# A change to a kernel

A Trainium2 kernel in raw Bass. Each change is traced through the code before it is run; then its result is given, and at the end why.

## The inputs

From the reference program:

~~~python
D_MODEL = 1024
BATCH = 1
SEQ = 1024
DEPTH = 1
DEC_BATCH = 8
DEC_SEQ = 8
PAST_LEN = 8192
PAGE_SIZE = 128
D_LRU = D_MODEL // 2
LRU_HEADS = 8
LRU_HD = D_LRU // LRU_HEADS
LRU_CONV = 4
LRU_C = 8.0
D_SC = D_MODEL // 4
SC_CONV = 3
MEM_HEADS = 4
MEM_HD = (D_MODEL // 4) // MEM_HEADS
D_MEM = MEM_HEADS * MEM_HD
N_MEM = 256
D_MIX = D_LRU + D_SC + D_MEM
D_IN = 2 * D_LRU + 3 * D_SC + D_MEM
PEER_HEADS = 8
N_KEYS = 128
N_EXPERTS = N_KEYS * N_KEYS
PEER_DK = 256
PEER_TOPK = 16
PEER_BLOCK = 128
LN_EPS = 1e-5
RMS_EPS = 1e-6
DEEPNORM_ALPHA = (2.0 * DEPTH) ** 0.25
DEEPNORM_BETA = (8.0 * DEPTH) ** -0.25
kernel_name = 'hymba_rglru_shortconv_peer_step'
~~~

The reference program's inputs, by name, type and shape:

~~~text
x_prompt: float32 [1, 1024, 1024]
x_sample: float32 [8, 8, 1024]
mem_prompt: float32 [1, 256, 1024]
cache_mem_k: float32 [1, 8, 256, 4, 64]
cache_mem_v: float32 [1, 8, 256, 4, 64]
state_lru_conv: float32 [1, 8, 3, 512]
state_lru_h: float32 [1, 8, 512]
state_sc_conv: float32 [1, 8, 2, 256]
w_in: float32 [1, 1024, 2048]
lru_conv_w: float32 [1, 4, 512]
lru_conv_b: float32 [1, 512]
w_rg_a: float32 [1, 8, 64, 64]
b_rg_a: float32 [1, 512]
w_rg_x: float32 [1, 8, 64, 64]
b_rg_x: float32 [1, 512]
lru_lambda: float32 [1, 512]
sc_conv_w: float32 [1, 3, 256]
w_mem_kv: float32 [1, 1024, 512]
g_lru: float32 [1, 512]
g_sc: float32 [1, 256]
g_mem: float32 [1, 256]
w_out: float32 [1, 1024, 1024]
ln1_g: float32 [1, 1024]
ln1_b: float32 [1, 1024]
peer_wq: float32 [1, 1024, 2048]
peer_keys: float32 [1, 8, 2, 128, 128]
peer_u: float32 [1, 16384, 1024]
peer_v: float32 [1, 16384, 1024]
ln2_g: float32 [1, 1024]
ln2_b: float32 [1, 1024]
~~~

## The kernel

This version passes the check below. Parts that the changes do not touch are left out, as marked.

~~~python
import numpy as np
import concourse.bass as bass
from concourse import mybir
F32 = mybir.dt.float32
U32 = mybir.dt.uint32
ALU = mybir.AluOpType
ACT = mybir.ActivationFunctionType
AX = mybir.AxisListType
P = 128
D = 1024
KD = D // P
SEQ, SB, SS = 1024, 8, 8
NS = SB * SS
NT = SEQ + NS
NTD = NT + NS
BLOCKS = [(0, 384), (384, 384), (768, 320)]
LASTP = SEQ - 768
D_LRU, D_SC, D_MEM = 512, 256, 256
CL, CS, CM = D_LRU // P, D_SC // P, D_MEM // P
HD, MH, NM = 64, 4, 256
MC = NM // P
LRU_CONV, SC_CONV = 4, 3
PH, DK, NK, TOPK = 8, 128, 128, 16
SIDES = 2 * PH
SLOTS = PH * TOPK
TILES = SEQ // P
GRP = TOPK
RING = 8
DIAGS = 4
ALPHA = 2.0 ** 0.25
LN_EPS, RMS_EPS = 1e-5, 1e-6
LRU_C = 8.0
LOW = -3.0e38
PARAMS = [("conv_w", LRU_CONV * CL), ("conv_b", CL), ("b_a", CL), ("b_x", CL), ("lam", CL),
          ("sc_w", SC_CONV * CS), ("g", CL + CS + CM), ("h0", CL * SB)]
PCOL, NPAR = {}, 0
# ... lines 37 to 39 left out
STATES = [("conv_p", CL * 3), ("h_p", CL), ("sc_p", CS * 2), ("conv_s", CL * SB * 3), ("h_s", CL * SB),
          ("sc_s", CS * SB * 2)]
SCOL, NST = {}, 0
# ... lines 43 to 46 left out
    def __init__(self, arena, at):
        self.arena, self.at = arena, at
    def take(self, cols):
        a = self.arena[:, self.at:self.at + cols]
        self.at += cols
        return a
class Chain:
    def __init__(self, eng, sem):
        self.eng, self.sem, self.n = eng, sem, 0
    def did(self, ins):
        ins.then_inc(self.sem, 1)
        self.n += 1
        return self.n
    def wait(self):
        self.eng.wait_ge(self.sem, self.n)
    def link(self, ins):
        self.did(ins)
        self.wait()
    def restart(self):
        self.eng.sem_clear(self.sem)
        self.n = 0
def build(nc, A, O):
    ctx = []
    def sem(name):
        s = nc.semaphore(name)
        ctx.append(s)
        return s.__enter__()
    def sb(name, shape, dt=F32):
        t = nc.sbuf_tensor(name, shape, dt)
        ctx.append(t)
        return t.__enter__()
    ARENA = 50432
# ... lines 79 to 86 left out
    wq = w.take(SIDES * KD * DK)
# ... lines 88 to 116 left out
    keysT = c.take(SIDES * NK)
# ... lines 118 to 121 left out
    wst = [c.take(KD * DK) for _ in range(2)]
    x1c = c.take(D)
    x1n = c.take(D)
    x1Tn = c.take(D).rearrange("p (k t) -> p k t", k=KD)
    junk = [c.take(D) for _ in range(2)]
    diag = [c.take(P) for _ in range(DIAGS)]
    qTs = [c.take(P) for _ in range(2)]
    cand = [c.take(TOPK * TOPK) for _ in range(2)]
    onehot = c.take(TOPK * TOPK)
    sk1, sk2 = c.take(NK), c.take(NK)
    yout = c.take(D)
    assert max(x.at for x in (r, a, b, c, n)) <= ARENA, [x.at for x in (r, a, b, c, n)]
    consts = sb("consts", [P, 3 * P + TOPK])
    ident, fold, ones = (consts[:, i * P:(i + 1) * P] for i in range(3))
    iota16 = consts[:, 3 * P:3 * P + TOPK]
# ... lines 137 to 143 left out
    eps = sb("eps", [P, 2])
    bst = sb("bst", [P, 12])
    mv = sb("mv", [P, 4])
# ... lines 147 to 149 left out
    top = sb("top", [P, TOPK])
# ... lines 151 to 153 left out
    eu = sb("eu", [P, TOPK], U32)
    idx_w = sb("idx_w", [P, 2 * SLOTS], U32)
    sc_n = sb("sc_n", [P, SLOTS])
    ga_c = sb("ga_c", [P, SLOTS])
    ex = sb("ex", [P, SLOTS])
    den = sb("den", [P, 2 * PH])
# ... lines 160 to 163 left out
    pt = nc.psum_tensor("ps", [P, 8 * 512], F32)
    ctx.append(pt)
    ps = pt.__enter__()
    bank = [ps[:, i * 512:(i + 1) * 512] for i in range(8)]
    ld = {k: sem("ld_" + k) for k in ("consts", "par", "cvst", "scst", "wrg", "memT", "wkv", "ln", "ckT", "cv",
                                      "wout", "wq", "keys", "x1T", "x1")}
    ld_xT = [sem(f"ld_xT{i}") for i in range(3)]
    ld_win = [sem(f"ld_win{i}") for i in range(4)]
    ld_xt = [sem(f"ld_xt{i}") for i in range(2)]
    st_kv, st_state, st_y = sem("st_kv"), sem("st_state"), sem("st_y")
# ... lines 174 to 188 left out
    w_staged, w_used, qt_mm, qt_cp, sk_mm, sk_used = (sem("w_staged"), sem("w_used"), sem("qt_mm"), sem("qt_cp"),
                                                      sem("sk_mm"), sem("sk_used"))
    g_exp_in, g_exp, idx_ready = sem("g_exp_in"), sem("g_exp"), sem("idx_ready")
    gath = [sem(f"gath{i}") for i in range(RING)]
    dots, gelus, diags, used, y_mm, y_free, x1c_free, x1c_ready = (
        sem("dots"), sem("gelus"), sem("diags"), sem("used"), sem("y_mm"), sem("y_free"), sem("x1c_free"),
        sem("x1c_ready"))
    yo_ready, yo_free, v2_done, sd2_done = sem("yo_ready"), sem("yo_free"), sem("v2_done"), sem("sd2_done")
    def pcol(name, i):
        return par[:, PCOL[name] + i:PCOL[name] + i + 1]
    UNITS = [("lru", i, [i, CL + i]) for i in range(CL)] + \
            [("sc", i, [2 * CL + i, 2 * CL + CS + i, 2 * CL + 2 * CS + i]) for i in range(CS)] + \
            [("q", 0, [2 * CL + 3 * CS, 2 * CL + 3 * CS + 1])]
    MORDER = [mm for _, _, ms in UNITS for mm in ms]
    JOB0 = [3 * sum(len(x[2]) for x in UNITS[:k]) for k in range(len(UNITS) + 1)]
    NU = len(UNITS)
    AT = TILES + 1
    NL = TILES + 1
    def seg(buf, halo):
        return buf[:, 0:halo + SEQ], buf[:, halo + SEQ:].rearrange("p (s t) -> p s t", s=SB)
    xlp, xls = seg(xl, 3)
    cxp, cxs = seg(cx, 2)
    def tok(buf):
        return buf[:, 0:SEQ], buf[:, SEQ:NT].rearrange("p (s t) -> p s t", s=SB)
    block = nc.Block()
    ctx.append(block)
    block = block.__enter__()
    @block.sync
    def _(sp):
        def load(name, dst, src):
            sp.dma_start(dst, src).then_inc(ld[name] if isinstance(name, str) else name, 16)
        load("consts", consts[:, :], A["consts"])
        load("par", par[:, :], A["par"])
# ... lines 222 to 251 left out
        for t in range(NL):
            sp.wait_ge(x1_done, t + 1)
            sp.dma_start(O["x1"][t * P:(t + 1) * P, :], x1o[t % 2]).then_inc(st_x1[t % 2], 16)
            if t + 2 < NL:
                load(ld_xt[t % 2], xt[t % 2], A["x_tok"][t + 2])
            sp.wait_ge(xt_cp, t + 1)
            sp.dma_start(O["x1T"][t * P:(t + 1) * P, :], x1To[t % 2]).then_inc(st_x1T[t % 2], 16)
        for i in range(2):
            cnt = len(range(i, NL, 2))
            sp.wait_ge(st_x1[i], 16 * cnt)
            sp.wait_ge(st_x1T[i], 16 * cnt)
        def x1T_of(row):
            return O["x1T"][bass.ds(row, P), :].rearrange("p (k t) -> p k t", k=KD)
        load("x1T", x1Tn, x1T_of(0))
        load("x1", x1n, O["x1"][0:P, :])
        sp.wait_ge(st_state, 16)
        sp.nop().then_inc(yo_free, 1)
        with sp.Fori(0, TILES) as tau:
            sp.wait_ge(qt_mm, (tau + 1) * SIDES + 2)
            load("x1T", x1Tn, x1T_of((tau + 1) * P))
            sp.wait_ge(x1c_ready, tau + 1)
            load("x1", x1n, O["x1"][bass.ds((tau + 1) * P, P), :])
            sp.wait_ge(yo_ready, tau + 1)
            sp.dma_start(O["y"][bass.ds(tau * P, P), :], yout).then_inc(st_y, 16)
            sp.wait_ge(st_y, 16 * (tau + 1))
            sp.nop().then_inc(yo_free, 1)
        sp.wait_ge(yo_ready, TILES + 1)
        sp.dma_start(O["y"][TILES * P:, :], yout).then_inc(st_y, 16)
        sp.wait_ge(st_y, 16 * (TILES + 1))
    @block.gpsimd
    def _(pool):
        def turn(turn_no):
            first = turn_no * GRP
            for half in range(2):
                pool.wait_ge(idx_ready, 2 * turn_no + half + 1)
                pool.sem_inc(turned, 1)
                for i in range(RING):
                    s = half * RING + i
                    pool.wait_ge(used, first + s + 1)
                    pool.sem_inc(turned, 1)
                    pool.indirect_dma_start(
                        out=ring[i], out_offset=None, in_=A["uv"],
                        in_offset=bass.IndirectOffsetOnAxis(ap=ibuf[half][:, i:i + 1], axis=0)).then_inc(gath[i], 16)
        with pool.Fori(0, TILES) as tau:
            with pool.Fori(0, PH) as h:
                turn(tau * PH + h)
        with pool.Fori(0, PH // 2) as h:
            turn(h + TILES * PH)
    @block.tensor
    def _(pe):
        mm = nc.tensor.matmul
        pe.wait_ge(ld["consts"], 16)
        pe.wait_ge(ld["memT"], 16)
        pe.wait_ge(ld["wkv"], 16)
        for c_ in range(MC):
            for k in range(KD):
# ... lines 308 to 330 left out
        def gates(c_):
            if c_ == 0:
                pe.wait_ge(ld["wrg"], 16)
            pe.wait_ge(conv_done, c_ + 1)
            for bi, (t0, tn) in enumerate(BLOCKS):
                for g in range(2):
                    job = (c_ * 3 + bi) * 2 + g
                    if job >= 2:
                        pe.wait_ge(gate_ev, job - 1)
                    mm(bank[3 + g][:, 0:tn], wrg_v[:, c_, g, :], xc[c_ % 2][:, t0:t0 + tn], start=True, stop=True)\
                        .then_inc(gate_mm, 1)
        def sumsq(k, first, last_, group):
            pe.wait_ge(sq_done, k + 1)
            if first and group:
                pe.wait_ge(rms_root, group)
            for bi, (t0, tn) in enumerate(BLOCKS):
                l_ = mm(bank[5 + bi][:, 0:tn], ones, sq[:, t0:t0 + tn], start=first, stop=last_)
            l_.then_inc(rms_mm, 1)
# ... lines 349 to 355 left out
        def transposes(t, heads):
            pe.wait_ge(s_norm, t + 1)
            if t >= 1:
                pe.wait_ge(t_copied, t)
            for j in range(heads * MC):
                last = nc.tensor.transpose(ps[:, 1024 + j * P:1024 + (j + 1) * P], prob[t % 2][:, j * P:(j + 1) * P],
                                           ident)
            last.then_inc(t_mm, 1)
        def scores(t):
            if t == 0:
                pe.wait_ge(evac_done, JOB0[NU])
            if t >= 1:
                pe.wait_ge(s_exp, t)
            for h in range(MH):
                lo = HD * (h % 2)
                j = (h % 2) * 2 + h // 2
                last = mm(ps[:, j * NM:(j + 1) * NM], qT[lo:lo + HD, h // 2, t * P:(t + 1) * P],
                          kT[lo:lo + HD, h // 2, :], start=True, stop=True)
            last.then_inc(s_mm, 1)
        def values(t):
            pe.wait_ge(t_copied, t + 1)
            if t >= 1:
                pe.wait_ge(ym_done, t)
            pv = probT[t % 2].rearrange("p (h c t) -> p h c t", h=MH, c=MC)
            for h in range(MH):
                lo = HD * (h % 2)
                for c_ in range(MC):
                    last = mm(bank[4][lo:lo + HD, (h // 2) * P:(h // 2) * P + P],
                              kv_v[:, c_, D_MEM + h * HD:D_MEM + (h + 1) * HD], pv[:, (h % 2) * 2 + h // 2, c_, :],
                              start=c_ == 0, stop=c_ == MC - 1)
            last.then_inc(pv_mm, 1)
# ... lines 387 to 428 left out
        def turn_x1(t):
            pe.wait_ge(x1_done, t + 1)
            if t >= 1:
                pe.wait_ge(xt_cp, t)
            for k in range(KD):
                last = nc.tensor.transpose(ps[:, 2048 + k * P:2048 + (k + 1) * P], x1o[t % 2][:, k * P:(k + 1) * P],
                                           ident)
            last.then_inc(xt_mm, 1)
# ... lines 437 to 446 left out
            if t >= 1:
                turn_x1(t - 1)
        turn_x1(NL - 1)
        def query(side, piece, tile):
            if side == 0:
                pe.wait_ge(ld["x1T"], 16 * (tile + 1))
            pe.wait_ge(w_staged, piece + 1)
            pe.wait_ge(qt_cp, piece + 1)
            for k in range(KD):
                last = mm(bank[2][:, 0:P], wst[side][:, k * P:(k + 1) * P], x1Tn[:, k, :], start=k == 0,
                          stop=k == KD - 1)
            last.then_inc(qt_mm, 1)
        def keyscore(side, piece, col):
            pe.wait_ge(qt_cp, piece + 2)
            pe.wait_ge(sk_used, piece + 1)
            mm(bank[3][:, 0:NK], qTs[side], keysT[:, bass.ds(col, NK)], start=True, stop=True).then_inc(sk_mm, 1)
        def turn(turn_no, tile=None, h=None):
            first = turn_no * GRP
            for s in range(GRP):
                pe.wait_ge(diags, first + s + 2)
                pe.wait_ge(gath[s % RING], turn_no * (16 * GRP // RING) + 16 * (s // RING + 1))
                v = ring[s % RING][:, D:2 * D]
                for hf in range(2):
                    last = mm(bank[hf], diag[s % DIAGS], v[:, hf * 512:(hf + 1) * 512], start=False, stop=False)
                last.then_inc(used, 1)
                if tile is None:
                    continue
                if s in (4, 10):
                    query(int(s == 10), tile * SIDES + h * 2 + int(s == 10), tile)
                if s in (8, 14):
                    keyscore(int(s == 14), tile * SIDES + h * 2 + int(s == 14), h * (2 * NK) + int(s == 14) * NK)
        def open_y(tile):
            pe.wait_ge(y_free, tile + 1)
            for hf in range(2):
                mm(bank[hf], zero[:, :], ln[:, hf * 512:(hf + 1) * 512], start=True, stop=False)
        def close_y():
            for hf in range(2):
                last = mm(bank[hf], zero[:, :], ln[:, hf * 512:(hf + 1) * 512], start=False, stop=True)
            last.then_inc(y_mm, 1)
        pe.wait_ge(pe_zero, 1)
        pe.wait_ge(ld["keys"], 16)
        pe.wait_ge(ld["ln"], 16)
        pe.nop().then_inc(qt_mm, 2)
        pe.nop().then_inc(sk_mm, 2)
        pe.wait_ge(ld["x1T"], 16)
        pe.nop().then_inc(used, RING)
        with pe.Fori(0, PH) as h:
            query(0, h * 2, 0)
            keyscore(0, h * 2, h * (2 * NK))
            query(1, h * 2 + 1, 0)
            keyscore(1, h * 2 + 1, h * (2 * NK) + NK)
        with pe.Fori(0, TILES) as tau:
            open_y(tau)
            with pe.Fori(0, PH) as h:
                turn(tau * PH + h, tau + 1, h)
            close_y()
        open_y(TILES)
        with pe.Fori(0, PH // 2) as h:
            turn(h + TILES * PH)
        close_y()
    @block.scalar
    def _(act):
        A_ = nc.scalar.activation
        act.wait_ge(prep_done, 1)
        A_(hb[:, CL:2 * CL], hb[:, 0:CL], ACT.Exp).then_inc(uexp_done, 1)
        def evac(k):
            kind, c_, ms = UNITS[k]
# ... lines 514 to 538 left out
        def square(k, src):
            if k >= 1:
                act.wait_ge(rms_mm, k)
            A_(sq, src, ACT.Square).then_inc(sq_done, 1)
# ... lines 543 to 555 left out
        def rms(group, width):
            done = (CL, CL + CS, CL + CS + CM)[group]
            act.wait_ge(rms_mm, done)
            for bi, (t0, tn) in enumerate(BLOCKS):
                last = A_(rmsb[:, t0:t0 + tn], bank[5 + bi][:, 0:tn], ACT.Sqrt, scale=1.0 / width, bias=eps[:, 0:1])
            last.then_inc(rms_root, 1)
# ... lines 562 to 578 left out
        def attend(t, heads, base):
            act.wait_ge(s_max, t + 1)
            if t >= 2:
                act.wait_ge(t_mm, t - 1)
            for h in range(heads):
                last = A_(prob[t % 2][:, h * NM:(h + 1) * NM], ps[:, base + h * NM:base + (h + 1) * NM], ACT.Exp,
                          scale=HD ** -0.5, bias=small[:, (t % 2) * 16 + 4 + h:(t % 2) * 16 + 5 + h],
                          accum_out=small[:, (t % 2) * 16 + 8 + h:(t % 2) * 16 + 9 + h])
            last.then_inc(s_exp, 1)
        def copyT(t, heads):
            act.wait_ge(t_mm, t + 1)
            if t >= 2:
                act.wait_ge(pv_mm, t - 1)
            A_(probT[t % 2][:, 0:heads * NM], ps[:, 1024:1024 + heads * NM], ACT.Copy).then_inc(t_copied, 1)
# ... lines 593 to 606 left out
        def dev(t):
            act.wait_ge(var_done, t + 1)
            A_(mv[:, 2:3], mv[:, 1:2], ACT.Sqrt, bias=eps[:, 1:2]).then_inc(sd_done, 1)
        def copy_x1T(t):
            act.wait_ge(xt_mm, t + 1)
            if t >= 2:
                act.wait_ge(st_x1T[t % 2], 16 * (t // 2))
            A_(x1To[t % 2], ps[:, 2048:2048 + D], ACT.Copy).then_inc(xt_cp, 1)
        for t in range(NL):
            dev(t)
            if t >= 1:
                copy_x1T(t - 1)
        copy_x1T(NL - 1)
        def stage(side, piece, h):
            act.wait_ge(qt_mm, piece + 1)
            A_(wst[side], wq[:, bass.ds(h * (2 * KD * DK) + side * (KD * DK), KD * DK)], ACT.Copy)\
                .then_inc(w_staged, 1)
        def copy_q(side, piece):
            act.wait_ge(qt_mm, piece + 3)
            act.wait_ge(sk_mm, piece + 1)
            A_(qTs[side], bank[2][:, 0:P], ACT.Copy).then_inc(qt_cp, 1)
        act.wait_ge(ld["wq"], 16)
        act.wait_ge(ld["x1"], 16)
        act.nop().then_inc(qt_cp, 1)
        def turn(turn_no, piece=None, h=None):
            first = turn_no * GRP
            for s in range(GRP):
                act.wait_ge(dots, first + s + 1)
                if s == 0:
                    act.wait_ge(diags, first + 1)
                A_(gel[:, s:s + 1], acts[:, s:s + 1], ACT.Gelu).then_inc(gelus, 1)
                if piece is not None:
                    if s in (1, 8):
                        stage(int(s == 8), piece + int(s == 8), h)
                    if s in (7, 13):
                        copy_q(int(s == 13), piece + int(s == 13))
        def gates_exp(tile):
            act.wait_ge(g_exp_in, tile + 1)
            A_(ex[:, :], ex[:, :], ACT.Exp).then_inc(g_exp, 1)
        def next_x1(tile):
            act.wait_ge(ld["x1"], 16 * (tile + 1))
            act.wait_ge(x1c_free, tile + 1)
            A_(x1c, x1n, ACT.Copy).then_inc(x1c_ready, 1)
        def dev2(tile):
            act.wait_ge(v2_done, tile + 1)
            A_(mv[:, 2:3], mv[:, 1:2], ACT.Sqrt, bias=eps[:, 1:2]).then_inc(sd2_done, 1)
        with act.Fori(0, PH) as h:
            for side in range(2):
                stage(side, h * 2 + side, h)
                copy_q(side, h * 2 + side)
        gates_exp(0)
        next_x1(0)
        with act.Fori(0, TILES) as tau:
            with act.Fori(0, PH) as h:
                turn(tau * PH + h, (tau + 1) * SIDES + h * 2, h)
            gates_exp(tau + 1)
            next_x1(tau + 1)
            dev2(tau)
        with act.Fori(0, PH // 2) as h:
            turn(h + TILES * PH)
        dev2(TILES)
    @block.vector
    def _(dve):
        V = nc.vector
        chain = Chain(dve, dve_c)
        link, did = chain.link, chain.did
        did(V.memset(eps[:, 0:1], RMS_EPS))
        did(V.memset(eps[:, 1:2], LN_EPS))
        V.memset(zero[:, :], 0.0).then_inc(pe_zero, 1)
        chain.wait()
        dve.wait_ge(ld["par"], 16)
        lam = par[:, PCOL["lam"]:PCOL["lam"] + CL]
        H = [hb[:, i * CL:(i + 1) * CL] for i in range(8)]
# ... lines 680 to 699 left out
        def save(name, width, c_, src, n_):
            dst = st[:, SCOL[name] + c_ * width:SCOL[name] + (c_ + 1) * width]
            if n_:
                dst = dst.rearrange("p (s t) -> p s t", s=SB)
            return V.tensor_copy(dst, src)
# ... lines 705 to 717 left out
        def conv(k):
            c_ = k
            did(V.tensor_copy(xls[:, :, 0:3], cvst[:, c_ * SB * 3:(c_ + 1) * SB * 3].rearrange("p (s t) -> p s t", s=SB)))
            chain.wait()
            dve.wait_ge(evac_done, JOB0[k] + 3)
            did(save("conv_p", 3, c_, xlp[:, SEQ:SEQ + 3], 0))
            did(save("conv_s", SB * 3, c_, xls[:, :, SS:SS + 3], 1))
            if k >= 2:
                dve.wait_ge(y_done, k - 1)
                dve.wait_ge(gate_mm, (k - 1) * 6)
            taps(xc[c_ % 2], xl, 3, "conv_w", c_, pcol("conv_b", c_))
            dve.nop().then_inc(conv_done, 1)
# ... lines 730 to 768 left out
        def norm(group, lo, hi):
            dve.wait_ge(rms_root, group + 1)
            link(V.reciprocal(rmsb, rmsb))
            for k in range(lo, hi):
                did(V.scalar_tensor_tensor(yT[:, k, 0:NT], yT[:, k, 0:NT], pcol("g", k), rmsb, ALU.mult, ALU.mult))
            chain.wait()
            dve.nop().then_inc(rms_done, 1)
# ... lines 776 to 785 left out
        def biases(t, heads, base):
            o = (t % 2) * 16
            dve.wait_ge(s_mm, t + 1)
            if t >= 2:
                dve.wait_ge(s_norm, t - 1)
            link(V.tensor_reduce(small[:, o:o + heads],
                                 ps[:, base:base + heads * NM].rearrange("p (h m) -> p h m", h=heads), AX.X, ALU.max))
            V.tensor_scalar(small[:, o + 4:o + 4 + heads], small[:, o:o + heads], -HD ** -0.5, None, ALU.mult)\
                .then_inc(s_max, 1)
        def normalize(t, heads):
            o = (t % 2) * 16
            dve.wait_ge(s_exp, t + 1)
            link(V.reciprocal(small[:, o + 12:o + 12 + heads], small[:, o + 8:o + 8 + heads]))
            for h in range(heads):
                pr = prob[t % 2][:, h * NM:(h + 1) * NM]
                did(V.tensor_scalar(pr, pr, small[:, o + 12 + h:o + 13 + h], None, ALU.mult))
            chain.wait()
            dve.nop().then_inc(s_norm, 1)
        def take_y(t):
            dve.wait_ge(pv_mm, t + 1)
            w_ = P if t < TILES else NS
            V.tensor_copy(yT[:, CL + CS:, t * P:t * P + w_],
                          bank[4][:, 0:CM * w_].rearrange("p (c t) -> p c t", c=CM)).then_inc(ym_done, 1)
# ... lines 809 to 836 left out
        for t in range(NL):
# ... lines 838 to 842 left out
            layernorm(xt[t % 2], ps[:, (t % 2) * D:(t % 2 + 1) * D], x1o[t % 2], x1o[t % 2], 0, var_done, sd_done, t,
                      z_done)
            dve.nop().then_inc(x1_done, 1)
        dve.wait_ge(ld["x1"], 16)
        for s_ in (sk_used, x1c_free, y_free, diags):
            dve.nop().then_inc(s_, 1)
        def top16(scr, src, vals, inds):
            link(V.max(vals[:, 0:8], src))
            did(V.max_index(inds[:, 0:8], vals[:, 0:8], src))
            link(V.match_replace(scr, vals[:, 0:8], src, LOW))
            link(V.max(vals[:, 8:16], scr))
            link(V.max_index(inds[:, 8:16], vals[:, 8:16], scr))
        def side_top(side, piece):
            dve.wait_ge(sk_mm, piece + 3)
            link(V.tensor_copy(sk1, bank[3][:, 0:NK]))
            dve.nop().then_inc(sk_used, 1)
            top16(sk2, sk1, val[:, side * TOPK:(side + 1) * TOPK], idx[:, side * TOPK:(side + 1) * TOPK])
        def b3(ap, inner):
            return (ap.unsqueeze(2) if inner else ap.unsqueeze(1)).broadcast_to([P, TOPK, TOPK])
        def head_top(h):
            v3 = cand[0].rearrange("p (i j) -> p i j", i=TOPK)
            oh = onehot.rearrange("p (i j) -> p i j", i=TOPK)
            did(V.tensor_copy(idxf[:, :], idx[:, :]))
            link(V.tensor_tensor(v3, b3(val[:, 0:TOPK], True), b3(val[:, TOPK:], False), ALU.add))
            top16(cand[1], cand[0], top, ci)
            did(V.tensor_scalar(ch[:, 0:TOPK], ci[:, :], 4, None, ALU.logical_shift_right))
            did(V.tensor_scalar(ch[:, TOPK:], ci[:, :], TOPK - 1, None, ALU.bitwise_and))
            chain.wait()
            for sd in range(2):
                link(V.tensor_tensor(oh, b3(ch[:, sd * TOPK:(sd + 1) * TOPK], True), b3(iota16, False), ALU.is_equal))
                link(V.tensor_tensor(oh, oh, b3(idxf[:, sd * TOPK:(sd + 1) * TOPK], False), ALU.mult))
                link(V.tensor_reduce(ef[:, sd * TOPK:(sd + 1) * TOPK], oh, AX.X, ALU.add))
            link(V.scalar_tensor_tensor(eu[:, :], ef[:, 0:TOPK], float(NK), ef[:, TOPK:], ALU.mult, ALU.add))
            for lo, hh in ((0, h), (P // 2, (h + PH // 2) % PH)):
                did(V.tensor_copy(idx_w[lo:lo + P // 2, bass.ds(hh * TOPK + SLOTS, TOPK)], eu[lo:lo + P // 2, :]))
                did(V.tensor_copy(sc_n[lo:lo + P // 2, bass.ds(hh * TOPK, TOPK)], top[lo:lo + P // 2, :]))
            chain.wait()
        def promote(tile):
            s3 = sc_n[:, :].rearrange("p (h k) -> p h k", h=PH)
            e3 = ex[:, :].rearrange("p (h k) -> p h k", h=PH)
            did(V.tensor_copy(idx_w[:, 0:SLOTS], idx_w[:, SLOTS:]))
            link(V.tensor_tensor(e3, s3, s3[:, :, 0:1].broadcast_to([P, PH, TOPK]), ALU.subtract))
            dve.nop().then_inc(g_exp_in, 1)
            dve.wait_ge(g_exp, tile + 1)
            link(V.tensor_reduce(den[:, 0:PH], e3, AX.X, ALU.add))
            link(V.reciprocal(den[:, PH:], den[:, 0:PH]))
            link(V.tensor_tensor(ga_c[:, :].rearrange("p (h k) -> p h k", h=PH), e3,
                                 den[:, PH:].unsqueeze(2).broadcast_to([P, PH, TOPK]), ALU.mult))
        def put_diag(first, s, sel):
            dve.wait_ge(gelus, first + s + 1)
            dve.wait_ge(used, first + s + 1 + RING - DIAGS)
            V.tensor_scalar(diag[s % DIAGS], sel, gel[:, s:s + 1], gbuf[:, s:s + 1], ALU.mult, ALU.mult)\
                .then_inc(diags, 1)
        def turn(turn_no, tile, sel, h, piece=None):
            first = turn_no * GRP
            dve.wait_ge(diags, first + 1)
            link(V.tensor_copy(gbuf[:, :], ga_c[:, bass.ds(h * GRP, GRP)]))
            dve.wait_ge(x1c_ready, tile + 1)
            for s in range(GRP):
                dve.wait_ge(gath[s % RING], turn_no * (16 * GRP // RING) + 16 * (s // RING + 1))
                V.tensor_tensor_reduce(out=junk[s % 2], in0=ring[s % RING][:, 0:D], in1=x1c, scale=1.0, scalar=0.0,
                                       op0=ALU.mult, op1=ALU.add, accum_out=acts[:, s:s + 1]).then_inc(dots, 1)
                if s >= 1:
                    put_diag(first, s - 1, sel)
                if s % RING == RING - 1:
                    V.tensor_copy(ibuf[s // RING][:, :], idx_w[:, bass.ds(h * GRP + (GRP + s + 1 - RING), RING)])\
                        .then_inc(idx_ready, 1)
                if piece is not None and s == 10:
                    side_top(0, piece)
            put_diag(first, GRP - 1, sel)
            if piece is not None:
                side_top(1, piece + 1)
                head_top(h)
        def finish(tile):
            dve.wait_ge(y_mm, tile + 1)
            dve.wait_ge(yo_free, tile + 1)
            link(V.scalar_tensor_tensor(yout, x1c, ALPHA, ps[:, 0:D], ALU.mult, ALU.add))
            dve.nop().then_inc(y_free, 1)
            dve.nop().then_inc(x1c_free, 1)
            for hf in range(2):
                did(V.bn_stats(bst[:, hf * 6:(hf + 1) * 6], yout[:, hf * 512:(hf + 1) * 512]))
            chain.wait()
            link(V.bn_aggr(mv[:, 0:2], bst[:, :]))
            dve.nop().then_inc(v2_done, 1)
            dve.wait_ge(sd2_done, tile + 1)
            link(V.reciprocal(mv[:, 3:4], mv[:, 2:3]))
            link(V.tensor_scalar(yout, yout, mv[:, 0:1], mv[:, 3:4], ALU.subtract, ALU.mult))
            link(V.tensor_tensor(yout, yout, ln_v[:, 2, :], ALU.mult))
            link(V.tensor_tensor(yout, yout, ln_v[:, 3, :], ALU.add))
            dve.nop().then_inc(yo_ready, 1)
        chain.wait()
        with dve.Fori(0, PH) as h:
            chain.restart()
            side_top(0, h * 2)
            side_top(1, h * 2 + 1)
            head_top(h)
        chain.restart()
        promote(0)
        for i in range(2):
            V.tensor_copy(ibuf[i][:, :], idx_w[:, i * RING:(i + 1) * RING]).then_inc(idx_ready, 1)
        with dve.Fori(0, TILES) as tau:
            with dve.Fori(0, PH) as h:
                chain.restart()
                turn(tau * PH + h, tau, ident, h, (tau + 1) * SIDES + h * 2)
            chain.restart()
            promote(tau + 1)
            finish(tau)
        with dve.Fori(0, PH // 2) as h:
            chain.restart()
            turn(h + TILES * PH, TILES, fold, h)
        chain.restart()
        finish(TILES)
    for x in reversed(ctx):
        x.__exit__(None, None, None)
INPUTS = ["consts", "par", "cvst", "scst", "wrg", "memT", "wkv", "w_in", "xT", "w_out", "ln", "ckT", "cv", "x_tok",
          "wq", "keys", "uv"]
def kernel(**inp):
# ... lines 960 to 962 left out
    def cols(v, n):
        v = v.reshape(-1, n, P)
        return np.ascontiguousarray(v.transpose(2, 1, 0).reshape(P, -1))
# ... lines 966 to 968 left out
    def by_k(m):
        return np.ascontiguousarray(m.reshape(-1, P, m.shape[1]).transpose(1, 0, 2))
# ... lines 971 to 981 left out
    consts = np.concatenate([np.eye(P), half[:, None] == half[None, :], np.ones((P, P)),
                             np.tile(np.arange(TOPK), (P, 1))], axis=1).astype(np.float32)
# ... lines 984 to 986 left out
    wq = i["peer_wq"][0].reshape(KD, P, SIDES, DK).transpose(1, 2, 0, 3)
    keys = i["peer_keys"][0].reshape(SIDES, NK, DK).transpose(2, 0, 1)
# ... lines 989 to 1000 left out
    for name in INPUTS:
        arr = np.ascontiguousarray(arrays[name], dtype=np.float32)
        feeds["in_" + name] = arr
        A[name] = nc.dram_tensor("in_" + name, arr.shape, F32, kind="ExternalInput").ap()
    O = {}
    for name, shape in (("kv", (NM, 2 * D_MEM)), ("states", (P, NST)), ("y", ((TILES + 1) * P, D))):
        O[name] = nc.dram_tensor("out_" + name, shape, F32, kind="ExternalOutput").ap()
    for name in ("x1", "x1T"):
        O[name] = nc.dram_tensor("scratch_" + name, ((TILES + 1) * P, D), F32).ap()
# ... lines 1010 to 1012 left out
    def state(name, n, *rest):
        w = n * int(np.prod(rest, dtype=int))
        v = st[:, SCOL[name]:SCOL[name] + w].reshape(P, n, *rest)
        axes = list(range(2, 2 + len(rest))) + [1, 0]
        return np.ascontiguousarray(v.transpose(axes)).reshape(*rest, n * P)
# ... lines 1018 to 1023 left out
~~~

## The check

Each version is built for the chip and then run in the instruction-level simulator with its race detector on. The run must end, and the outputs must be finite and agree with the reference within bounds. A version can fail by a data race, a semaphore race, a deadlock, NaN or inf, wrong values, a read of memory that it has not written, or a refusal by the build. The simulator fills memory that was never written with NaN and refuses most reads of bytes that still belong to an earlier tile. The race detector takes semaphore waits and drains, with what follows from them, as order. Queue order serves between TensorE's matmuls and transposes, except in the row-tile case below; on another engine it does not order a compute instruction's write after an earlier compute instruction's read, whatever the distance. It also counts as data races, when nothing orders them, two engines on one PSUM bank and 32-partition quadrant, reads included; two matmuls from different row tiles of one tiling mode into one bank and quadrant; and two Pool instructions in which different Q7 cores both read or both write the same 16 partitions, the cores being counted from each operand's start partition. A wait on an engine's compute instruction covers its earlier compute instructions. Most reads of SBUF or PSUM bytes last written under another tensor's name are refused, padding included.

## Change 1, to the kernel above

~~~diff
--- before.py
+++ after.py
@@ -130,6 +130,7 @@
     onehot = c.take(TOPK * TOPK)
     sk1, sk2 = c.take(NK), c.take(NK)
     yout = c.take(D)
+    x1T0 = yout.rearrange("p (k t) -> p k t", k=KD)
     assert max(x.at for x in (r, a, b, c, n)) <= ARENA, [x.at for x in (r, a, b, c, n)]
     consts = sb("consts", [P, 3 * P + TOPK])
     ident, fold, ones = (consts[:, i * P:(i + 1) * P] for i in range(3))
@@ -166,7 +167,7 @@
     ps = pt.__enter__()
     bank = [ps[:, i * 512:(i + 1) * 512] for i in range(8)]
     ld = {k: sem("ld_" + k) for k in ("consts", "par", "cvst", "scst", "wrg", "memT", "wkv", "ln", "ckT", "cv",
-                                      "wout", "wq", "keys", "x1T", "x1")}
+                                      "wout", "wq", "keys", "x1T0", "x1T", "x1")}
     ld_xT = [sem(f"ld_xT{i}") for i in range(3)]
     ld_win = [sem(f"ld_win{i}") for i in range(4)]
     ld_xt = [sem(f"ld_xt{i}") for i in range(2)]
@@ -213,6 +214,35 @@
     block = nc.Block()
     ctx.append(block)
     block = block.__enter__()
+    ONE, EARLY, LATE = (0, 4), (0, 2), (7, 2)
+    STAGE, QUERY, COPY_Q, KEYS, TOP = 0, 1, 3, 4, 6
+    TOP0_EXP = TOP
+    TAIL = 12
+    def due(routes, s, step):
+        return [(r_, side) for r_ in routes for side in range(2) if r_[3][0] + side * r_[3][1] + step == s]
+    def tile0_turn(h):
+        return [(h * 2 + 2, 0, h + 2, EARLY), (h * 2 + 3, 1, h, LATE)]
+    def next_turn(tile, h):
+        return [(tile * PH + h, tile, h, ONE)]
+    LEAD = 2
+    def all_turns(eng, turn, begin, end):
+        begin(0)
+        with eng.Fori(0, PH - LEAD) as h:
+            turn(h, 0, h, tile0_turn(h))
+        with eng.Fori(PH - LEAD, PH) as h:
+            turn(h, 0, h, next_turn(1, h))
+        end(0)
+        with eng.Fori(1, TILES) as tau:
+            begin(tau)
+            turn(tau * PH, tau, 0, next_turn(tau + 1, 0), True)
+            with eng.Fori(1, PH) as h:
+                turn(tau * PH + h, tau, h, next_turn(tau + 1, h))
+            end(tau)
+        begin(TILES)
+        turn(TILES * PH, TILES, 0, [], True)
+        with eng.Fori(1, PH // 2) as h:
+            turn(h + TILES * PH, TILES, h, [])
+        end(TILES)
     @block.sync
     def _(sp):
         def load(name, dst, src):
@@ -262,25 +292,30 @@
             sp.wait_ge(st_x1T[i], 16 * cnt)
         def x1T_of(row):
             return O["x1T"][bass.ds(row, P), :].rearrange("p (k t) -> p k t", k=KD)
-        load("x1T", x1Tn, x1T_of(0))
+        load("x1T0", x1T0, x1T_of(0))
         load("x1", x1n, O["x1"][0:P, :])
+        load("x1T", x1Tn, x1T_of(P))
         sp.wait_ge(st_state, 16)
+        sp.wait_ge(x1c_ready, 1)
+        load("x1", x1n, O["x1"][P:2 * P, :])
         sp.nop().then_inc(yo_free, 1)
-        with sp.Fori(0, TILES) as tau:
+        with sp.Fori(1, TILES) as tau:
             sp.wait_ge(qt_mm, (tau + 1) * SIDES + 2)
             load("x1T", x1Tn, x1T_of((tau + 1) * P))
             sp.wait_ge(x1c_ready, tau + 1)
             load("x1", x1n, O["x1"][bass.ds((tau + 1) * P, P), :])
-            sp.wait_ge(yo_ready, tau + 1)
-            sp.dma_start(O["y"][bass.ds(tau * P, P), :], yout).then_inc(st_y, 16)
-            sp.wait_ge(st_y, 16 * (tau + 1))
+            sp.wait_ge(yo_ready, tau)
+            sp.dma_start(O["y"][bass.ds(tau * P - P, P), :], yout).then_inc(st_y, 16)
+            sp.wait_ge(st_y, tau * 16)
             sp.nop().then_inc(yo_free, 1)
-        sp.wait_ge(yo_ready, TILES + 1)
-        sp.dma_start(O["y"][TILES * P:, :], yout).then_inc(st_y, 16)
-        sp.wait_ge(st_y, 16 * (TILES + 1))
+        for t in (TILES - 1, TILES):
+            sp.wait_ge(yo_ready, t + 1)
+            sp.dma_start(O["y"][t * P:(t + 1) * P, :], yout).then_inc(st_y, 16)
+            sp.wait_ge(st_y, 16 * (t + 1))
+            sp.nop().then_inc(yo_free, 1)
     @block.gpsimd
     def _(pool):
-        def turn(turn_no):
+        def turn(turn_no, tile, h, routes, tail=False):
             first = turn_no * GRP
             for half in range(2):
                 pool.wait_ge(idx_ready, 2 * turn_no + half + 1)
@@ -292,11 +327,9 @@
                     pool.indirect_dma_start(
                         out=ring[i], out_offset=None, in_=A["uv"],
                         in_offset=bass.IndirectOffsetOnAxis(ap=ibuf[half][:, i:i + 1], axis=0)).then_inc(gath[i], 16)
-        with pool.Fori(0, TILES) as tau:
-            with pool.Fori(0, PH) as h:
-                turn(tau * PH + h)
-        with pool.Fori(0, PH // 2) as h:
-            turn(h + TILES * PH)
+        all_turns(pool, turn, lambda tile: None, lambda tile: None)
+    def is_tile0(tile):
+        return isinstance(tile, int) and tile == 0
     @block.tensor
     def _(pe):
         mm = nc.tensor.matmul
@@ -447,20 +480,27 @@
             if t >= 1:
                 turn_x1(t - 1)
         turn_x1(NL - 1)
-        def query(side, piece, tile):
+        def query(route, side):
+            R_, tile, h, _ = route
+            src = x1Tn if not is_tile0(tile) else x1T0
             if side == 0:
-                pe.wait_ge(ld["x1T"], 16 * (tile + 1))
-            pe.wait_ge(w_staged, piece + 1)
-            pe.wait_ge(qt_cp, piece + 1)
+                if is_tile0(tile):
+                    pe.wait_ge(ld["x1T0"], 16)
+                else:
+                    pe.wait_ge(ld["x1T"], tile * 16)
+            pe.wait_ge(w_staged, R_ * 2 + (side + 1))
+            pe.wait_ge(qt_cp, R_ * 2 + (side + 1))
             for k in range(KD):
-                last = mm(bank[2][:, 0:P], wst[side][:, k * P:(k + 1) * P], x1Tn[:, k, :], start=k == 0,
+                last = mm(bank[2][:, 0:P], wst[side][:, k * P:(k + 1) * P], src[:, k, :], start=k == 0,
                           stop=k == KD - 1)
             last.then_inc(qt_mm, 1)
-        def keyscore(side, piece, col):
-            pe.wait_ge(qt_cp, piece + 2)
-            pe.wait_ge(sk_used, piece + 1)
-            mm(bank[3][:, 0:NK], qTs[side], keysT[:, bass.ds(col, NK)], start=True, stop=True).then_inc(sk_mm, 1)
-        def turn(turn_no, tile=None, h=None):
+        def keyscore(route, side):
+            R_, tile, h, _ = route
+            pe.wait_ge(qt_cp, R_ * 2 + (side + 2))
+            pe.wait_ge(sk_used, R_ * 2 + (side + 1))
+            mm(bank[3][:, 0:NK], qTs[side], keysT[:, bass.ds(h * (2 * NK) + side * NK, NK)], start=True, stop=True)\
+                .then_inc(sk_mm, 1)
+        def turn(turn_no, tile, h, routes, tail=False):
             first = turn_no * GRP
             for s in range(GRP):
                 pe.wait_ge(diags, first + s + 2)
@@ -469,17 +509,15 @@
                 for hf in range(2):
                     last = mm(bank[hf], diag[s % DIAGS], v[:, hf * 512:(hf + 1) * 512], start=False, stop=False)
                 last.then_inc(used, 1)
-                if tile is None:
-                    continue
-                if s in (4, 10):
-                    query(int(s == 10), tile * SIDES + h * 2 + int(s == 10), tile)
-                if s in (8, 14):
-                    keyscore(int(s == 14), tile * SIDES + h * 2 + int(s == 14), h * (2 * NK) + int(s == 14) * NK)
+                for r_, side in due(routes, s, QUERY):
+                    query(r_, side)
+                for r_, side in due(routes, s, KEYS):
+                    keyscore(r_, side)
         def open_y(tile):
             pe.wait_ge(y_free, tile + 1)
             for hf in range(2):
                 mm(bank[hf], zero[:, :], ln[:, hf * 512:(hf + 1) * 512], start=True, stop=False)
-        def close_y():
+        def close_y(tile):
             for hf in range(2):
                 last = mm(bank[hf], zero[:, :], ln[:, hf * 512:(hf + 1) * 512], start=False, stop=True)
             last.then_inc(y_mm, 1)
@@ -488,22 +526,12 @@
         pe.wait_ge(ld["ln"], 16)
         pe.nop().then_inc(qt_mm, 2)
         pe.nop().then_inc(sk_mm, 2)
-        pe.wait_ge(ld["x1T"], 16)
         pe.nop().then_inc(used, RING)
-        with pe.Fori(0, PH) as h:
-            query(0, h * 2, 0)
-            keyscore(0, h * 2, h * (2 * NK))
-            query(1, h * 2 + 1, 0)
-            keyscore(1, h * 2 + 1, h * (2 * NK) + NK)
-        with pe.Fori(0, TILES) as tau:
-            open_y(tau)
-            with pe.Fori(0, PH) as h:
-                turn(tau * PH + h, tau + 1, h)
-            close_y()
-        open_y(TILES)
-        with pe.Fori(0, PH // 2) as h:
-            turn(h + TILES * PH)
-        close_y()
+        with pe.Fori(0, LEAD) as h:
+            for side in range(2):
+                query((h, 0, h, None), side)
+                keyscore((h, 0, h, None), side)
+        all_turns(pe, turn, open_y, close_y)
     @block.scalar
     def _(act):
         A_ = nc.scalar.activation
@@ -617,53 +645,59 @@
             if t >= 1:
                 copy_x1T(t - 1)
         copy_x1T(NL - 1)
-        def stage(side, piece, h):
-            act.wait_ge(qt_mm, piece + 1)
+        def stage(route, side):
+            R_, _, h, _ = route
+            act.wait_ge(qt_mm, R_ * 2 + (side + 1))
             A_(wst[side], wq[:, bass.ds(h * (2 * KD * DK) + side * (KD * DK), KD * DK)], ACT.Copy)\
                 .then_inc(w_staged, 1)
-        def copy_q(side, piece):
-            act.wait_ge(qt_mm, piece + 3)
-            act.wait_ge(sk_mm, piece + 1)
+        def copy_q(route, side):
+            R_ = route[0]
+            act.wait_ge(qt_mm, R_ * 2 + (side + 3))
+            act.wait_ge(sk_mm, R_ * 2 + (side + 1))
             A_(qTs[side], bank[2][:, 0:P], ACT.Copy).then_inc(qt_cp, 1)
         act.wait_ge(ld["wq"], 16)
         act.wait_ge(ld["x1"], 16)
         act.nop().then_inc(qt_cp, 1)
-        def turn(turn_no, piece=None, h=None):
+        def softmax_exp(k):
+            act.wait_ge(g_exp_in, k + 1)
+            A_(ex[:, :], ex[:, :], ACT.Exp).then_inc(g_exp, 1)
+        def next_x1(tile):
+            act.wait_ge(ld["x1"], tile * 16 + 16)
+            act.wait_ge(x1c_free, tile + 1)
+            A_(x1c, x1n, ACT.Copy).then_inc(x1c_ready, 1)
+        def dev2(tile):
+            act.wait_ge(v2_done, tile + 1)
+            A_(mv[:, 2:3], mv[:, 1:2], ACT.Sqrt, bias=eps[:, 1:2]).then_inc(sd2_done, 1)
+        def turn(turn_no, tile, h, routes, tail=False):
             first = turn_no * GRP
             for s in range(GRP):
                 act.wait_ge(dots, first + s + 1)
                 if s == 0:
                     act.wait_ge(diags, first + 1)
                 A_(gel[:, s:s + 1], acts[:, s:s + 1], ACT.Gelu).then_inc(gelus, 1)
-                if piece is not None:
-                    if s in (1, 8):
-                        stage(int(s == 8), piece + int(s == 8), h)
-                    if s in (7, 13):
-                        copy_q(int(s == 13), piece + int(s == 13))
-        def gates_exp(tile):
-            act.wait_ge(g_exp_in, tile + 1)
-            A_(ex[:, :], ex[:, :], ACT.Exp).then_inc(g_exp, 1)
-        def next_x1(tile):
-            act.wait_ge(ld["x1"], 16 * (tile + 1))
-            act.wait_ge(x1c_free, tile + 1)
-            A_(x1c, x1n, ACT.Copy).then_inc(x1c_ready, 1)
-        def dev2(tile):
-            act.wait_ge(v2_done, tile + 1)
-            A_(mv[:, 2:3], mv[:, 1:2], ACT.Sqrt, bias=eps[:, 1:2]).then_inc(sd2_done, 1)
-        with act.Fori(0, PH) as h:
+                for r_, side in due(routes, s, STAGE):
+                    stage(r_, side)
+                for r_, side in due(routes, s, COPY_Q):
+                    copy_q(r_, side)
+                if tail and s == TAIL:
+                    dev2(tile - 1)
+                for r_, side in due(routes, s, TOP0_EXP):
+                    if side == 1 and is_tile0(r_[1]):
+                        softmax_exp(r_[2])
+        def end(tile):
+            if is_tile0(tile):
+                softmax_exp(PH)
+            elif not (isinstance(tile, int) and tile == TILES):
+                softmax_exp(tile + PH)
+            if not (isinstance(tile, int) and tile == TILES):
+                next_x1(tile + 1)
+        next_x1(0)
+        with act.Fori(0, LEAD) as h:
             for side in range(2):
-                stage(side, h * 2 + side, h)
-                copy_q(side, h * 2 + side)
-        gates_exp(0)
-        next_x1(0)
-        with act.Fori(0, TILES) as tau:
-            with act.Fori(0, PH) as h:
-                turn(tau * PH + h, (tau + 1) * SIDES + h * 2, h)
-            gates_exp(tau + 1)
-            next_x1(tau + 1)
-            dev2(tau)
-        with act.Fori(0, PH // 2) as h:
-            turn(h + TILES * PH)
+                stage((h, 0, h, None), side)
+                copy_q((h, 0, h, None), side)
+            softmax_exp(h)
+        all_turns(act, turn, lambda tile: None, end)
         dev2(TILES)
     @block.vector
     def _(dve):
@@ -852,14 +886,14 @@
             link(V.match_replace(scr, vals[:, 0:8], src, LOW))
             link(V.max(vals[:, 8:16], scr))
             link(V.max_index(inds[:, 8:16], vals[:, 8:16], scr))
-        def side_top(side, piece):
-            dve.wait_ge(sk_mm, piece + 3)
+        def side_top(route, side):
+            dve.wait_ge(sk_mm, route[0] * 2 + (side + 3))
             link(V.tensor_copy(sk1, bank[3][:, 0:NK]))
             dve.nop().then_inc(sk_used, 1)
             top16(sk2, sk1, val[:, side * TOPK:(side + 1) * TOPK], idx[:, side * TOPK:(side + 1) * TOPK])
         def b3(ap, inner):
             return (ap.unsqueeze(2) if inner else ap.unsqueeze(1)).broadcast_to([P, TOPK, TOPK])
-        def head_top(h):
+        def head_top(route):
             v3 = cand[0].rearrange("p (i j) -> p i j", i=TOPK)
             oh = onehot.rearrange("p (i j) -> p i j", i=TOPK)
             did(V.tensor_copy(idxf[:, :], idx[:, :]))
@@ -873,17 +907,28 @@
                 link(V.tensor_tensor(oh, oh, b3(idxf[:, sd * TOPK:(sd + 1) * TOPK], False), ALU.mult))
                 link(V.tensor_reduce(ef[:, sd * TOPK:(sd + 1) * TOPK], oh, AX.X, ALU.add))
             link(V.scalar_tensor_tensor(eu[:, :], ef[:, 0:TOPK], float(NK), ef[:, TOPK:], ALU.mult, ALU.add))
-            for lo, hh in ((0, h), (P // 2, (h + PH // 2) % PH)):
+            if is_tile0(route[1]):
+                tile0_gates(route[2])
+                return
+            for lo, hh in ((0, route[2]), (P // 2, (route[2] + PH // 2) % PH)):
                 did(V.tensor_copy(idx_w[lo:lo + P // 2, bass.ds(hh * TOPK + SLOTS, TOPK)], eu[lo:lo + P // 2, :]))
                 did(V.tensor_copy(sc_n[lo:lo + P // 2, bass.ds(hh * TOPK, TOPK)], top[lo:lo + P // 2, :]))
             chain.wait()
+        def tile0_gates(h):
+            did(V.tensor_copy(idx_w[:, bass.ds(h * TOPK, TOPK)], eu[:, :]))
+            link(V.tensor_scalar(ex[:, 0:TOPK], top[:, :], top[:, 0:1], None, ALU.subtract))
+            dve.nop().then_inc(g_exp_in, 1)
+            dve.wait_ge(g_exp, h + 1)
+            link(V.tensor_reduce(den[:, 0:1], ex[:, 0:TOPK], AX.X, ALU.add))
+            link(V.reciprocal(den[:, 1:2], den[:, 0:1]))
+            link(V.tensor_scalar(ga_c[:, bass.ds(h * TOPK, TOPK)], ex[:, 0:TOPK], den[:, 1:2], None, ALU.mult))
         def promote(tile):
             s3 = sc_n[:, :].rearrange("p (h k) -> p h k", h=PH)
             e3 = ex[:, :].rearrange("p (h k) -> p h k", h=PH)
             did(V.tensor_copy(idx_w[:, 0:SLOTS], idx_w[:, SLOTS:]))
             link(V.tensor_tensor(e3, s3, s3[:, :, 0:1].broadcast_to([P, PH, TOPK]), ALU.subtract))
             dve.nop().then_inc(g_exp_in, 1)
-            dve.wait_ge(g_exp, tile + 1)
+            dve.wait_ge(g_exp, tile + PH)
             link(V.tensor_reduce(den[:, 0:PH], e3, AX.X, ALU.add))
             link(V.reciprocal(den[:, PH:], den[:, 0:PH]))
             link(V.tensor_tensor(ga_c[:, :].rearrange("p (h k) -> p h k", h=PH), e3,
@@ -893,8 +938,10 @@
             dve.wait_ge(used, first + s + 1 + RING - DIAGS)
             V.tensor_scalar(diag[s % DIAGS], sel, gel[:, s:s + 1], gbuf[:, s:s + 1], ALU.mult, ALU.mult)\
                 .then_inc(diags, 1)
-        def turn(turn_no, tile, sel, h, piece=None):
+        def turn(turn_no, tile, h, routes, tail=False):
             first = turn_no * GRP
+            sel = fold if isinstance(tile, int) and tile == TILES else ident
+            chain.restart()
             dve.wait_ge(diags, first + 1)
             link(V.tensor_copy(gbuf[:, :], ga_c[:, bass.ds(h * GRP, GRP)]))
             dve.wait_ge(x1c_ready, tile + 1)
@@ -907,18 +954,23 @@
                 if s % RING == RING - 1:
                     V.tensor_copy(ibuf[s // RING][:, :], idx_w[:, bass.ds(h * GRP + (GRP + s + 1 - RING), RING)])\
                         .then_inc(idx_ready, 1)
-                if piece is not None and s == 10:
-                    side_top(0, piece)
-            put_diag(first, GRP - 1, sel)
-            if piece is not None:
-                side_top(1, piece + 1)
-                head_top(h)
-        def finish(tile):
+                sides = due(routes, s, TOP)
+                if s == GRP - 1:
+                    put_diag(first, s, sel)
+                    sides = [x for s_ in range(s, s + GRP) for x in due(routes, s_, TOP)]
+                for r_, side in sides:
+                    side_top(r_, side)
+                    if side == 1:
+                        head_top(r_)
+                if tail and s == TAIL:
+                    finish(tile - 1)
+        def residual(tile):
             dve.wait_ge(y_mm, tile + 1)
             dve.wait_ge(yo_free, tile + 1)
             link(V.scalar_tensor_tensor(yout, x1c, ALPHA, ps[:, 0:D], ALU.mult, ALU.add))
             dve.nop().then_inc(y_free, 1)
             dve.nop().then_inc(x1c_free, 1)
+        def finish(tile):
             for hf in range(2):
                 did(V.bn_stats(bst[:, hf * 6:(hf + 1) * 6], yout[:, hf * 512:(hf + 1) * 512]))
             chain.wait()
@@ -930,27 +982,21 @@
             link(V.tensor_tensor(yout, yout, ln_v[:, 2, :], ALU.mult))
             link(V.tensor_tensor(yout, yout, ln_v[:, 3, :], ALU.add))
             dve.nop().then_inc(yo_ready, 1)
+        def end(tile):
+            chain.restart()
+            if not (isinstance(tile, int) and tile == TILES):
+                promote(tile + 1)
+            residual(tile)
         chain.wait()
-        with dve.Fori(0, PH) as h:
+        with dve.Fori(0, LEAD) as h:
             chain.restart()
-            side_top(0, h * 2)
-            side_top(1, h * 2 + 1)
-            head_top(h)
+            for side in range(2):
+                side_top((h, 0, h, None), side)
+            head_top((h, 0, h, None))
         chain.restart()
-        promote(0)
         for i in range(2):
             V.tensor_copy(ibuf[i][:, :], idx_w[:, i * RING:(i + 1) * RING]).then_inc(idx_ready, 1)
-        with dve.Fori(0, TILES) as tau:
-            with dve.Fori(0, PH) as h:
-                chain.restart()
-                turn(tau * PH + h, tau, ident, h, (tau + 1) * SIDES + h * 2)
-            chain.restart()
-            promote(tau + 1)
-            finish(tau)
-        with dve.Fori(0, PH // 2) as h:
-            chain.restart()
-            turn(h + TILES * PH, TILES, fold, h)
-        chain.restart()
+        all_turns(dve, turn, lambda tile: None, end)
         finish(TILES)
     for x in reversed(ctx):
         x.__exit__(None, None, None)
~~~

### Trace

1. The diff in order.
 - `x1T0` is a view of `yout`, with a new semaphore `ld["x1T0"]`.
 - The schedule helpers `due`, `tile0_turn`, `next_turn` and `all_turns` are added. `LEAD = 2`, with slot pairs `ONE`, `EARLY` and `LATE`.
 - sync: tile 0's x1T goes to `yout` and tile 1's to `x1Tn`. `x1n` is reloaded after `x1c_ready` 1, and the y store lags one tile.
 - gpsimd: `all_turns` drives the same gathers.
 - tensor: `query` and `keyscore` take routes (banks 2 and 3, `qt_mm`, `sk_mm`). The prologue does 2 heads instead of 8.
 - scalar: `stage`, `copy_q`, `softmax_exp` and `dev2` move, and `g_exp` counts change.
 - vector: `tile0_gates` writes `idx_w`, `ex`, `den` and `ga_c`. `promote(0)` is removed, and `finish` splits into `residual` and `finish`.

2. Route numbers. The prologue gives R = 0, 1. Tile 0 turns h = 0..5 give R = 2h+2 (tile 0, head h+2) and 2h+3 (tile 1, head h), so R = 2..13. Turns 6 and 7 give R = 8+h = 14, 15 (tile 1, heads 6 and 7). Tile 1 turn 0 gives 16, and tile 7 turn 7 gives 71. There is no gap and no repeat, so piece 2R+side rises by one each time.

3. Does an EARLY pair deadlock? Steps: stage s=0,2; query 1,3; copy_q 3,5; keyscore 4,6; top 6,8. For turn 0, R=2 and pieces are 4 and 5.
 - `qt_mm` starts at 2. Query 4 waits `qt_cp` 5 (1 plus copies 0..3, held).
 - Copy 4 on scalar at s=3 waits `qt_mm` 7, which is query 4. Query 5 at s=3 waits `qt_cp` 6, which is copy 4.
 - Keyscore 5 at s=6 waits `sk_used` 6, which is the side top of piece 4 at vector s=6. That one waits `sk_mm` 7, keyscore 4 at PE s=4.
 - PE s=4 needs `diags` first+6, which is diagonal 4, issued by vector at s=5.
 
 No cycle.

4. LATE, pieces 6 and 7: stage 7,9; query 8,10; copy 10,12; keys 11,13; top 13,15. Keyscore 6 waits `sk_used` 7, the top of piece 5 at vector s=8. The last top lands at s=15 after `put_diag(first, s, sel)`, so PE s=13 already has its diagonal. ONE gives tops at 6 and 10. Bank 2 and bank 3 handovers are waited on both sides. These close.

5. Are the indices present in time? Turn h copies slot h+1 of `idx_w` at s=7 and s=15. In tile 0, heads 0 and 1 come from the prologue and head h+2 from turn h at s=8, so slot h+1 was filled one turn earlier. Turn 7 reads column 128, slot 0 of tile 1. Its lower half is head 0 (turn 0) and its upper half is head 4 (turn 4). At tile 1, promotion reads all 8 slots. The last writes are slots 7 and 3 in turn 7. Closed by the `chain.wait()` in `head_top`.

6. Can the x1T0 load collide with `yout`? Residual 0 waits `y_mm` 1, and the `close_y` matmuls follow every tile 0 query on the in-order PE. The wait on `sp.wait_ge(st_state, 16)` now follows this load. The placement of `st` is not printed, so no overlap can be shown. The load itself starts after all `x1_done`, `xt_cp` and store waits. The x1T counts also hold: tile 1 waits 16, and sync at tau=1 waits `qt_mm` 34 (32 queries) before tile 2's load. Tile 8 waits 128, which is eight loads.

7. y and x1c. `yo_free` is 1 before the loop and tau+1 after each trip. `residual(tau)` waits tau+1, so y of tile tau-1 has been stored. The finish of tile 0 is in tile 1 turn 0 at s=12, and scalar's `dev2` is at s=12 after gelu 12. Vector issued dot 12 before `finish`, so the `v2_done`/`sd2_done` handshake moves. Tile 8: `yo_free` reaches 1+7+1 = 9, which matches. `x1n` tile 1 waits `x1c_ready` 1; `next_x1(1)` waits `ld["x1"]` 32 and `x1c_free` 2. Good.

8. Exp handshake counts. Tile 0 contributes 8, waits h+1 for h=0..7. `promote(1)` raises `g_exp_in` to 9 and waits `g_exp` 1+8 = 9; scalar's `softmax_exp(PH)` waits 9. `promote(8)` waits 16 and scalar's `softmax_exp(15)` waits 16. Scalar runs head h+2's exp at s=8, after gelu 8, whose dot vector issues before its top. Counts close.

9. Extents of the same handshake. Who writes `ex` before its first read? `ex = sb("ex", [P, SLOTS])` is its own tensor of 128 columns. Before the change, `promote(0)` wrote all 128 through `e3` before any Exp. That call is gone. The first writer now is
 `link(V.tensor_scalar(ex[:, 0:TOPK], top[:, :], top[:, 0:1], None, ALU.subtract))`,
 which covers columns 0..15. The next reader is
 `A_(ex[:, :], ex[:, :], ACT.Exp).then_inc(g_exp, 1)`,
 which covers columns 0..127.

10. Does another line fill columns 16..127? The printed setup memsets cover `eps` and `zero` only. No printed input load targets `ex`, and its other writer, `promote(1)`, comes at the end of tile 0. The prologue's `softmax_exp(0)` therefore reads 112 never-written columns per partition, which the simulator fills with NaN. The wait on `g_exp_in` ≥ 1 orders only the 16 written columns, and the schedule has no influence on this.

11. Would the NaN reach an output? `tile0_gates` reduces `ex[:, 0:TOPK]` only, and `promote(1)` overwrites every column before its own Exp. The useful numbers would stay finite. The failure is the read itself.

12. Remaining new accesses. `den[:, 0:1]` and `den[:, 1:2]` are written before being read. `ga_c` slot h+2 is written in turn h and read in turn h+2 on one engine, with linked waits between. `idx_w[:, 0:SLOTS]` is filled on all 128 partitions for tile 0. The per-partition scalar `top[:, 0:1]` sits behind the linked `top16`. `ex` rewrites wait on the previous `g_exp`. No second fault.

13. Weighing. The schedule, the counts and the aliases close on the printed lines, except that the placement of `st` stays unseen. The full-width Exp over a 16-column write is met in the first prologue trip on every schedule. The forecast is a refused read of never-written bytes; a report phrased as NaN on the way is the near alternative, with the same cause.

Verdict before the run: it reads memory that it has not written, or goes out of bounds (chance of passing: 6 in 100).

### Result

The version read memory that it had not written, or went out of bounds.

~~~text
RuntimeError: Attempt to read data for sbuf tensor ex (id: 29) accessed memory that's partially uninitialized
~~~

## Trying a fix

Steps 9 and 10 found this fault: the refused tensor `ex` has 128 columns, of which `tile0_gates` writes 16 before `softmax_exp` reads all. The tile 0 calls need a 16-column extent, while `promote` still needs all 128.

~~~diff
--- before.py
+++ after.py
@@ -659,7 +659,7 @@
         act.wait_ge(ld["x1"], 16)
         act.nop().then_inc(qt_cp, 1)
-        def softmax_exp(k):
+        def softmax_exp(k, width=SLOTS):
             act.wait_ge(g_exp_in, k + 1)
-            A_(ex[:, :], ex[:, :], ACT.Exp).then_inc(g_exp, 1)
+            A_(ex[:, 0:width], ex[:, 0:width], ACT.Exp).then_inc(g_exp, 1)
         def next_x1(tile):
             act.wait_ge(ld["x1"], tile * 16 + 16)
@@ -684,5 +684,5 @@
                 for r_, side in due(routes, s, TOP0_EXP):
                     if side == 1 and is_tile0(r_[1]):
-                        softmax_exp(r_[2])
+                        softmax_exp(r_[2], TOPK)
         def end(tile):
             if is_tile0(tile):
@@ -697,5 +697,5 @@
                 stage((h, 0, h, None), side)
                 copy_q((h, 0, h, None), side)
-            softmax_exp(h)
+            softmax_exp(h, TOPK)
         all_turns(act, turn, lambda tile: None, end)
         dev2(TILES)
~~~

Both tile 0 calls now read exactly the 16 columns written before `g_exp_in` rises, and the calls in `end` keep the full width that `promote` writes. No semaphore count or allocation changes. The first run stopped in the prologue, so the later schedule was never exercised. The main remaining risk is the `x1T0` load into `yout` before the `st_state` wait, since the placement of `st` is not printed. A pass is likely. Chance of passing: 84 in 100.

The patched version passed the check.

The pass confirms that matching the width of both tile 0 calls to the 16 columns written is enough, and that the schedule behind them runs clean in the simulator; the patched version was not run on a chip. The patch cures the fault: the read of unwritten columns is gone. It gives up no overlap and no part of the change. The hunks were run only together.

## Why change 1 failed

The rule that decides the case is the check's own: memory must be written before it is read. The removed `promote(0)` had protected the full-width Exp, because its `tensor_tensor` into `e3` wrote every column first. The message names the tensor and no instruction. The patch narrows only the two tile 0 calls of `softmax_exp` and the run then passes, so the full-width read in those calls is the fault; that the prologue's call was the one refused follows from its place as the first of them.

On a chip (not run) the stale 112 columns would not reach a result. The reduction reads `ex[:, 0:TOPK]`, ScalarE works element by element, and `promote(1)` overwrites every column before they are used. By the code, only the checker objects.

The trace in hindsight. Steps 9 and 10 decided it, and step 11 correctly kept the useful values finite. Recounted: R runs 0 to 71, `g_exp` reaches 9 for `promote(1)` and 16 for `promote(8)`, and `yo_free` reaches 9 for `residual(8)`.

Step 6 left the placement of `st` open because its allocation is not printed, and step 10 spoke of the printed setup only. The refused read bears step 10 out. The patched version keeps the same schedule, counts and `x1T0` alias and passes, which supports steps 3 to 8 and 12 for the simulator only. No second fault was reported.

To carry over. When a change removes a full-width producer and puts a per-head one in its place, compare the columns written with the columns that each consumer reads, on whichever engine, at its first trip; matching semaphore counts say nothing about extent.
